# A change to a kernel

A Trainium2 kernel in raw Bass. Each change is traced through the code before it is run; then its result is given, and at the end why.

## The inputs

From the reference program:

~~~python
D_MODEL = 2048
BATCH = 1
SEQ = 256
DEPTH = 1
D_MIX = D_MODEL
SSD_WIDTH = D_MIX // 2
ATT_WIDTH = D_MIX - SSD_WIDTH
SSD_HEAD_DIM = 64
SSD_HEADS = SSD_WIDTH // SSD_HEAD_DIM
SSD_GROUPS = 2
SSD_STATE = 128
SSD_CHUNK = 128
CONV_WIDTH = 4
CONV_CH = SSD_WIDTH + 2 * SSD_GROUPS * SSD_STATE
ATT_HEAD_DIM = 64
ATT_HEADS = ATT_WIDTH // ATT_HEAD_DIM
ATT_KV_HEADS = 4
ATT_GROUP = ATT_HEADS // ATT_KV_HEADS
KV_WIDTH = ATT_KV_HEADS * ATT_HEAD_DIM
CMP_BLOCK = 32
CMP_STRIDE = 16
CMP_HIDDEN = 256
SEL_BLOCK = 64
N_SELECT = 16
WINDOW = 512
Q_BLOCK = 128
N_BRANCH = 3
ROPE_THETA = 500000.0
ROPE_DIM = ATT_HEAD_DIM // 4
D_FF = -((-8 * D_MODEL) // (3 * 256)) * 256
NORM_EPS = 1e-6
NEG_INF = -1e30
FORCE_SCORE = 1e4
IN_WIDTHS = (SSD_WIDTH, CONV_CH, SSD_HEADS, ATT_WIDTH, KV_WIDTH, KV_WIDTH, KV_WIDTH, KV_WIDTH, KV_WIDTH, KV_WIDTH, ATT_HEADS * N_BRANCH)
D_IN = sum(IN_WIDTHS)
D_MIX_2 = D_MODEL
D_FOX = D_MIX_2 // 2
D_HGRN = D_MIX_2 - D_FOX
FOX_HEADS = 8
def setup_inputs(seed=0):
    out = dict(first_inputs(seed))
    for name, value in second_inputs(seed + 1).items():
        if name != "x":
            out[name + "_2"] = value
    return out
def setup_inputs(seed=0):
    import zlib
    import numpy as np
    out = dict(_drawn_inputs(seed))
    spreads = {}
    factors = {'conv_b': 2.723,
     'cmp_pe_k': 8.0,
     'g_mix_pre_2': 2.698,
     'g_hgrn_out_2': 34.892,
     'g_mix_post_2': 32.732,
     'g_ffn_pre_2': 41.439,
     'conv_b_2': 40.329,
     'g_ffn_post_2': 187.303,
     'g_ple_in_2': 189.705,
     'g_ple_post_2': 200.0}
    for name, (base, spread) in spreads.items():
        noise = np.random.default_rng([zlib.crc32(name.encode()), seed]).standard_normal(out[name].shape)
        drawn = base * np.exp(spread * noise) if base else spread * noise
        out[name] = jnp.asarray(drawn.astype(out[name].dtype))
    for name, factor in factors.items():
        out[name] = (out[name] * factor).astype(out[name].dtype)
    return out
~~~

## The kernel

This version passes the check below. Parts that the changes do not touch are left out, as marked.

~~~python
from contextlib import ExitStack
import numpy as np
import concourse.bass as bass
from concourse import mybir
F32 = mybir.dt.float32
F32R = mybir.dt.float32r
U8 = mybir.dt.uint8
ALU = mybir.AluOpType
ACT = mybir.ActivationFunctionType
AX = mybir.AxisListType
ds = bass.ds
P = 128
TOK = 256
NT = TOK // P
D = 2048
KT = D // P
# ... lines 17 to 26 left out
CMP_BLOCK, CMP_STRIDE, CMP_HID = 32, 16, 256
NCMP = (TOK - CMP_BLOCK) // CMP_STRIDE + 1
# ... lines 29 to 51 left out
C_COS = C_CMP + NT * NCMP
# ... lines 53 to 60 left out
def constants():
# ... lines 62 to 70 left out
    for t in range(NT):
        pos = t * P + i
        end = np.arange(NCMP) * CMP_STRIDE + CMP_BLOCK - 1
        c[:, C_CMP + t * NCMP:C_CMP + (t + 1) * NCMP] = end[None, :] <= pos[:, None]
# ... lines 75 to 101 left out
def plan():
    full = lambda w, n: [(w, c * CW, CW) for c in range(n)]
    pairs = lambda a, b, off: [x for c in range(NFF) for x in ((a, c * CW, CW), (b, off + c * CW, CW))]
    table = [
        ("in1", [("w_in", c0, w) for c0, w in IN1], KT),
        ("out1", full("w_out", 4), KT),
        ("ffn1", pairs("w_gate", "w_up", 0), KT),
        ("down1", full("w_down", 4), FKT),
        ("in2", [("w_in_2", c0, w) for c0, w in IN2], KT),
        ("out2", full("w_out_2", 4), KT),
        ("ffn2", pairs("w_up_2", "w_up_2", FF), KT),
        ("down2", full("w_down_2", 4), FKT),
        ("proj", full("w_ple_proj_2", 4), PLE // P),
        ("ple", full("w_ple_gate_2", 4), KT),
# ... lines 116 to 124 left out
def two_blocks(nc, a, upto=99):
# ... lines 126 to 128 left out
    with ctx:
        def at(name, shape, dt, offset):
            size = int(np.prod(shape[1:])) * (1 if dt == U8 else 4)
            assert offset % 32 == 0 and offset + size <= nc.sbuf_usable_end, (name, offset + size)
            return nc.alloc_sbuf_tensor_at(name, shape, dt, offset=offset)
# ... lines 134 to 141 left out
        AH = at("AH", [P, KT, TOK], F32R, o_a)
        AL = at("AL", [P, KT, TOK], F32R, o_a + KT * TOK * 4)
# ... lines 144 to 147 left out
        o_c = o_a + 2 * KT * TOK * 4
        C = at("C", [P, C_N], F32, o_c)
# ... lines 150 to 160 left out
        SM = at("SM", [P, 16], F32, o_c)
        o_c += 64
        EPSC = at("EPSC", [P, 8], F32, o_c)
        o_c += 32
        PS = at("PS", [P, NT, 4], F32, o_c)
        o_c += 32
        GP = at("GP", [P, D], F32, o_c)
        o_gp = (o_c + 511) // 512 * 512
        o_b = o_gp + D * 4
        XN = at("XN", [P, NT, D], F32, o_b)
        OH2 = at("OH2", [P, KT, TOK], F32R, o_b + NT * D * 4)
        OL2 = at("OL2", [P, KT, TOK], F32R, o_b + NT * D * 4 + KT * TOK * 4)
        XT = at("XT", [P, NT, SSD_W], F32, o_gp)
        MF = at("MF", [P, len(LEVELS) * P], F32, o_gp)
        PCT = at("PCT", [P, 2, NT, 2, P], F32, o_gp)
        ZS = at("ZS", [P, NT, W_KS], F32, o_gp + 4096)
        QT = at("QT", [P, 8, TOK], F32, o_b)
        QU0 = at("QU0", [P, 4, TOK], F32, o_b + 4096)
        KTT = at("KTT", [P, 2, NKV, TOK], F32, o_b + 8192)
        M = at("M", [P, NT, SSD_H, P], F32, o_b)
        OHS = at("OHS", [P, 8, TOK], F32R, o_b)
        OLS = at("OLS", [P, 8, TOK], F32R, o_b + 8192)
        S = at("S", [P, 3, 2, 2, TOK], F32, o_b + 16384)
        PT = at("PT", [P, 2, 2, 4, P], F32, o_b + 28672)
        XD = at("XD", [P, NT, SSD_W], F32, o_b + 16384)
        XS = at("XS", [P, SSD_W], F32, o_b + 24576)
        STA = at("STA", [P, SSD_G, CW], F32, o_b + 28672)
        YOFF = at("YOFF", [P, SSD_W], F32, o_b + 32768)
        JUNK = at("JUNK", [P, NT, SSD_W], F32, o_b + 16384)
        OHA = at("OHA", [P, 8, TOK], F32R, o_b + 36864)
        OLA = at("OLA", [P, 8, TOK], F32R, o_b + 45056)
        W1K = at("W1K", [P, KT, CMP_HID], F32, o_b + 16384)
        W1V = at("W1V", [P, KT, CMP_HID], F32, o_b + 32768)
        KVD = at("KVD", [P, 2, NT, NKV, 2, HD], F32, o_b + 49152)
        KSD = at("KSD", [P, NT, NKV, 2, HD], F32, o_b + 49152)
        BD = at("BD", [P, NKV, 4, HD], F32, o_b + 53248)
        KFK = at("KFK", [P, KT, 60], F32, o_b + 57344)
        KFV = at("KFV", [P, KT, 60], F32, o_b + 61184)
# ... lines 199 to 205 stand in the diff
        HK = at("HK", [P, 2, 60], F32, o_x + 10368)
        W2K = at("W2K", [P, 2, 2, HD], F32, o_x + 4096)
        W2V = at("W2V", [P, 2, HD], F32, o_x + 5120)
        RK = at("RK", [P, 4, NKV, ROPE_HALF], F32, o_x + 5632)
        KCB = at("KCB", [P, NKV, 32], F32, o_x + 10880)
        CBM = at("CBM", [P, NT * SSD_G, P], F32, o_x + 9216)
        YS = at("YS", [P, NT, SSD_W], F32, o_x)
        BT = at("BT", [P, SSD_G, P], F32, o_x + 8192)
        o_z = o_x + 12416
        ZZ = at("ZZ", [P, NT, SSD_W], F32, o_z)
        VR = at("VR", [P, 6, P], F32, o_z)
        ZW = at("ZW", [P, NT, 2 * W_KW], F32, o_z)
        ZC = at("ZC", [P, NT, W_KC], F32, o_z + 3072)
        PC = at("PC", [P, NT, 8, 32], F32, o_z + 4480)
        AT = at("AT", [P, 224], F32, o_z + 6528)
        CX = at("CX", [P, 64], F32, o_z + 7424)
        CM = at("CM", [P, NT, NCMP], F32, o_z + 7680)
        o_q = o_z + 8192
        ZQ0 = at("ZQ0", [P, NT, W_Q], F32, o_q)
        ZQ1 = at("ZQ1", [P, NT, W_Q], F32, o_q + 4096)
        QU1 = at("QU1", [P, 4, TOK], F32, o_q)
        AL_ = at("AL_", [P, 2, 8, P], F32, o_q)
        SD = at("SD", [P, 16, 16], F32, o_q + 8192)
        in1_homes = [ZC[:], ZQ0[:], ZS[:], ZW[:, :, 0:W_KW], ZW[:, :, W_KW:2 * W_KW], ZQ1[:]]
        in1_homes += [ZX[:, :, i * W_XB:(i + 1) * W_XB] for i in (3, 2, 1, 0)] + [ZZ[:, :, 0:CW], ZZ[:, :, CW:2 * CW]]
        def in1_home(c):
            return in1_homes[c]
        GATES = ZW[:, :, O_GATE - O_KW:O_GATE - O_KW + 3 * NH]
        DTS = ZX[:, :, CONV1:CONV1 + SSD_H]
        NM, SUM = AT[:, 96:160], AT[:, 160:224]
        FH = at("FH", [P, FKT, TOK], F32R, o_b)
        FL = at("FL", [P, FKT, TOK], F32R, o_b + FKT * TOK * 4)
        SG = at("SG", [P, NT, CW], F32, o_gp)
        HT = at("HT", [P, NT, CW], F32, o_gp + 4096)
        UT = at("UT", [P, NT, CW], F32, o_gp)
        GC = at("GC", [P, 4, TOK], F32, o_gp + 4096)
        UC = at("UC", [P, 4, TOK], F32, o_b + 2 * FKT * TOK * 4)
        Z2 = at("Z2", [P, NT, D_IN2], F32, o_b)
# ... lines 244 to 267 left out
        GS = at("GS", [P, NT, CW], F32, o_b + NT * D * 4 + 2 * KT * TOK * 4)
        pg = ctx.enter_context(nc.psum_tensor("pg", [P, 4, CW], F32))
        pt = ctx.enter_context(nc.psum_tensor("pt", [P, 4, CW], F32))
# ... lines 271 to 279 left out
        bc_landed, p_landed, cmpw_landed, gain_landed = sem("bc_landed"), sem("p_landed"), sem("cmpw_landed"), sem("gain_landed")
# ... lines 281 to 289 left out
        kc_turned, kflat, hid_sum, hid_act = sem("kc_turned"), sem("kflat"), sem("hid_sum"), sem("hid_act")
# ... lines 291 to 305 left out
        q_turned, q_out, cs_sum, cs_ready, cs_exp = sem("q_turned"), sem("q_out"), sem("cs_sum"), sem("cs_ready"), sem("cs_exp")
# ... lines 307 to 339 left out
        def bc(ap, *shape):
            return ap.to_broadcast([P, *shape])
# ... lines 342 to 413 left out
        def _(pool):
# ... lines 415 to 434 left out
            def load_w1(w, dst, i, step):
                pool.wait_ge(step_used, step)
                rows = slice(i * (D // 4), (i + 1) * (D // 4))
                load(dst[:, 4 * i:4 * i + 4, :], a[w][0, rows].rearrange("(k p) n -> p k n", p=P), cmpw_landed)
            def twice(dst, z, c0):
                for t in range(NT):
                    for h in range(NKV):
                        src = z[:, t, c0 + h * HD:c0 + (h + 1) * HD].unsqueeze(1).to_broadcast([P, 2, HD])
# ... lines 443 to 445 left out
            def rope(z):
                for t in range(NT):
                    x = z[:, t, 0:NKV * HD].rearrange("p (h d) -> p h d", d=HD)
                    x1, x2 = x[:, :, 0:ROPE_HALF], x[:, :, ROPE_HALF:2 * ROPE_HALF]
                    cs = bc(C[:, C_COS + t * ROPE_HALF:C_COS + (t + 1) * ROPE_HALF].unsqueeze(1), NKV, ROPE_HALF)
                    sn = bc(C[:, C_SIN + t * ROPE_HALF:C_SIN + (t + 1) * ROPE_HALF].unsqueeze(1), NKV, ROPE_HALF)
# ... lines 452 to 461 left out
            if upto >= 2:
# ... lines 463 to 467 left out
                for i in range(4):
                    load_w1("cmp_w1_k", W1K, i, 10 + 2 * i)
                for i in range(4):
                    load_w1("cmp_w1_v", W1V, i, 18 + i)
                pool.wait_ge(step_used, 22)
                for i in range(2):
                    load(W2K[:, :, i, :], a["cmp_w2_k"][0].rearrange("(k p) n -> p k n", p=P), cmpw_landed)
                load(W2V[:], a["cmp_w2_v"][0].rearrange("(k p) n -> p k n", p=P), cmpw_landed)
# ... lines 476 to 505 left out
        def _(act):
# ... lines 507 to 514 left out
            def split(n, d=0, w=None):
# ... lines 516 to 521 left out
                A(whi[:, n % RING, 0:w], raw[:, n % RING, 0:w], ACT.Copy).then_inc(hi_ready, 1)
# ... lines 523 to 542 left out
            def evac_copy(dst, g, scale=1.0):
                def f(c, dc, used):
# ... lines 545 to 551 left out
                    A(dst[:, 0, ds(dc * CW + g["chunks"][c][1], w)], pg[:, b, 0:w], ACT.Copy, scale=scale).then_inc(chunk_out[0], 1)
                return f
            def evac_in1(c):
# ... lines 555 to 559 left out
                A(in1_home(c)[:, 0], in1_bank(c, 0)[:, 0:w], ACT.Copy, scale=SM[:, 4:5]).then_inc(chunk_out[0], 1)
# ... lines 561 to 577 left out
            def norm(i, src, n, junk, dst):
                squares(i, src, junk)
                take_root(i, n)
                if dst is not None:
                    act.wait_ge(rstd_ready, i + 1)
                    A(dst, src, ACT.Copy, scale=SM[:, 4:5]).then_inc(xn0, 1)
            def root_table():
                A(EPSC[:, 2:3], EPSC[:, 0:1], ACT.Sqrt)
            def prep(p, cols, hi, c, kt0=0):
                for g in (2 * c, 2 * c + 1):
                    act.wait_ge(turned, quarters(p) + g + 1)
                    src = pt[:, g % 4, :].rearrange("p (k n) -> p k n", k=2)
                    for k in range(2):
# ... lines 591 to 593 left out
                        ins = A(hi[:, kt - kt0, :], src[:, k, :], ACT.Copy, scale=sc)
# ... lines 595 to 597 left out
            def silu(k0, k1):
                act.wait_ge(cv_sum, 12 - k0)
                A(XC[:, k0:k1, :], XC[:, k0:k1, :], ACT.Silu).then_inc(cv_act, 1)
# ... lines 601 to 606 left out
            def z_gate(i):
                chunks_read(act, Z_IN + i)
                z = ZZ[:, :, i * CW:(i + 1) * CW]
                A(z, z, ACT.Silu).then_inc(z_silu, 1)
            def x_back(i):
                act.wait_ge(xt_turned, i + 1)
                act.wait_ge(consts_set, 3)
                if i:
                    A(BT[:].rearrange("p g n -> p (g n)"), pt[:, 2, 0:2 * P], ACT.Copy)
                A(XT[:, :, (1 - i) * CW:(2 - i) * CW], pt[:, 0:2, :], ACT.Copy).then_inc(xt_out, 1)
            def dt_exps():
                act.wait_ge(dt_u, 1)
                A(SD[:, 2:4, :], SD[:, 2:4, :], ACT.Exp, scale=-1.0).then_inc(dt_exp, 1)
                A(SD[:, 14, :], BV[:, B_ALOG:B_ALOG + 16], ACT.Exp).then_inc(dt_exp, 1)
            def dt_log():
                act.wait_ge(dt_u, 2)
                A(SD[:, 6:8, :], SD[:, 4:6, :], ACT.Ln).then_inc(dt_ln, 1)
            def decays():
                act.wait_ge(acum_ready, 1)
                A(SD[:, 11:13, :], SD[:, 11:13, :], ACT.Exp).then_inc(decay_col, 1)
            def seg_lower(n, h0, h1):
                t, g = n // 2, n % 2
                if n == 0 and h0 == 0:
                    act.wait_ge(adt_ready, 1)
                    act.wait_ge(q_turned, 10)
                if n >= 2:
                    act.wait_ge(seg_sum, n - 1)
                for h in range(h0, h1):
                    k = 8 * g + h
                    ins = A(AL_[:, g, h, :], C[:, C_LOW:C_LOW + P], ACT.Copy, scale=SD[:, 2 + t, k:k + 1])
                if h1 == 8:
                    ins.then_inc(seg_low, 1)
            def seg_decay(n):
                t, g = n // 2, n % 2
                act.wait_ge(seg_sum, n + 1)
                A(M[:, t, 8 * g:8 * g + 8, :], pt[:, 0:2, :].rearrange("p b (h n) -> p (b h) n", n=P), ACT.Exp).then_inc(seg_exp, 1)
            def states():
                act.wait_ge(st_sum, 1)
# ... lines 645 to 659 stand in the diff
                act.wait_ge(cmp_sum, 1)
                for e in range(2):
                    pr = slice(64 * e, 64 * e + 64)
                    A(KCB[pr, :, 16 * e:16 * e + NCMP], pt[pr, 1, 256:316].rearrange("p (h i) -> p h i", h=NKV), ACT.Copy)\
                        .then_inc(cmp_kv, 1)
            def q_copy(n):
                act.wait_ge(q_turned, n + 1)
                if n < 2:
                    dst, src = (QU0[:], QT[:, 0:4, :])[n], pt[:, 2 - 2 * n:4 - 2 * n, :].rearrange("p b (c n) -> p (b c) n", n=TOK)
                else:
                    x = (n - 2) % 4
                    dst, src = (QU1[:, x, :] if n < 6 else QT[:, 4 + x, :]), misc[:, 0:TOK]
                A(dst, src, ACT.Copy).then_inc(q_out, 1)
            def k_copy(b):
                act.wait_ge(k_turned, b + 1)
                A(KTT[:, b], pt[:, 2:4, :].rearrange("p b (c n) -> p (b c) n", n=TOK), ACT.Copy).then_inc(k_out, 1)
            def gate():
                chunks_read(act, GATE_IN)
                act.wait_ge(kc_turned, 4)
                A(AT[:, 0:96].rearrange("p (t g) -> p t g", t=2), GATES, ACT.Sigmoid).then_inc(gates, 1)
            def cs_soft(i):
                act.wait_ge(cs_ready, i + 1)
                A(SC[:], SC[:], ACT.Exp).then_inc(cs_exp, 1)
            def pc_copy(n):
                act.wait_ge(pc_turned, n + 1)
                if n == 0:
                    act.wait_ge(consts_set, 3)
                    A(PCT[:, 0].rearrange("p t k n -> p (t k n)"), pt[:, 2, :], ACT.Copy).then_inc(pct_ready, 1)
                else:
                    A(PCT[:, 1, n - 1].rearrange("p k n -> p (k n)"), misc[:, 0:TOK], ACT.Copy).then_inc(pct_ready, 1)
            def s_soft(u):
                nk = P * (1 + UNITS[u][1])
                act.wait_ge(s_max, u + 1)
                for j in range(4):
                    x = S[:, u % 3, j // 2, j % 2, 0:nk]
                    ins = A(x, x, ACT.Exp, bias=NM[:, 4 * u + j:4 * u + j + 1], scale=HD ** -0.5,
                            accum_out=SUM[:, 4 * u + j:4 * u + j + 1])
                ins.then_inc(s_exp, 1)
            def p_copy(v, kb):
# ... lines 699 to 701 left out
                A(PT[:, v % 2, kb], bank4(2), ACT.Copy).then_inc(p_out, 1)
            def o_high(v):
                b, t, kv = UNITS[v]
                act.wait_ge(o_sum, v + 1)
                A(OHA[:, 2 * kv:2 * kv + 2, t * P:(t + 1) * P], pt[:, 3, 0:TOK].rearrange("p (x n) -> p x n", x=2), ACT.Copy).then_inc(o_hi, 1)
# ... lines 707 to 813 left out
            def f1_hi(c, d):
                act.wait_ge(f_turned, c + d)
                A(FH[:, ds((d + c - 1) * 4, 4), :], pt[:, 0:2, :].rearrange("p b (c n) -> p (b c) n", n=TOK), ACT.Copy)\
                    .then_inc(f_hi, 1)
            def f1_silu(c, d):
# ... lines 819 to 824 left out
                for t in range(NT):
                    A(SG[:, t, :], pg[:, b + t, :], ACT.Silu, scale=SM[:, 4 + t:5 + t]).then_inc(chunk_out[t], 1)
            def f2_up(c, d):
# ... lines 828 to 830 left out
                A(UT[:, 0, :], pg[:, b, :], ACT.Copy, scale=SM[:, 4:5]).then_inc(chunk_out[0], 1)
                act.wait_ge(c_sum, 2 * c - 1 + d * 2)
                A(GC[:], GC[:], ACT.Silu).then_inc(c_silu, 1)
# ... lines 834 to 841 left out
            def f2_gate(c, d):
# ... lines 843 to 848 left out
                A(UT[:, 0, :], pg[:, b, :], ACT.Copy, scale=SM[:, 4:5]).then_inc(chunk_out[0], 1)
            def f2_hi(c, d):
                act.wait_ge(c_prod, c + d)
                A(FH[:, ds((d + c - 1) * 4, 4), :], UC[:], ACT.Copy).then_inc(f_hi, 1)
# ... lines 853 to 859 left out
            def fox_q():
                act.wait_ge(fq_turned, 1)
                A(QF[:], pt[:].rearrange("p b (c n) -> p (b c) n", n=TOK), ACT.Copy).then_inc(fq_out, 1)
# ... lines 863 to 867 left out
            def fox_sums():
                act.wait_ge(fc_sum, 1)
                A(CB[:], pt[:].rearrange("p b (c n) -> p (b c) n", n=TOK), ACT.Copy, scale=-1.0).then_inc(fc_out, 1)
            def fox(u):
# ... lines 872 to 879 left out
                if 1 <= u < 9:
# ... lines 881 to 884 left out
                    A(PF[:, (u - 1) % 2, :, 0:t + 1, :],
                      bank4(2).rearrange("p (j k) n -> p j k n", j=2)[:, :, 0:t + 1, :], ACT.Copy).then_inc(fp_out, 1)
# ... lines 887 to 895 left out
            def hgrn_sums():
                act.wait_ge(hc_sum, 1)
                A(CUM[:].rearrange("p t n -> p (t n)"), pt[:].rearrange("p b n -> p (b n)"), ACT.Copy).then_inc(hc_out, 1)
            def hgrn_q():
                act.wait_ge(hq_turned, 1)
                A(HQ[:].rearrange("p t n -> p (t n)"), pt[:].rearrange("p b n -> p (b n)"), ACT.Copy).then_inc(hq_out, 1)
# ... lines 902 to 914 left out
            def lv_copy(l):
                act.wait_ge(lv_sum, l + 2)
                b = lv_bank(l)
                if l == 0:
                    A(HX[:], pt[:, 0:2, :].rearrange("p b (h n) -> p (b h) n", n=P), ACT.Copy).then_inc(lv_copied, 1)
# ... lines 920 to 924 left out
                for m in range(64 // w):
                    r = slice(2 * w * m, 2 * w * m + w)
                    ins = A(dst[r, :, 2 * w * m + w:2 * w * (m + 1)], src[r, :, w * m:w * (m + 1)], ACT.Copy)
# ... lines 928 to 935 left out
            def hg_gate(i):
                chunks_read(act, G["in2"]["C"] + HG0_IN + i)
                x = Z2[:, :, O2_HG + i * CW:O2_HG + (i + 1) * CW]
                A(x, x, ACT.Silu).then_inc(hg_silu, 1)
            pre0 = lambda c: lambda: prep(0, lambda k: V_ATTN + k, AH, c)
            act.wait_ge(consts_set, 2)
            A(EPSC[:, 3:4], EPSC[:, 0:1], ACT.Copy)
# ... lines 943 to 1008 left out
            def p_parts():
                act.wait_ge(p_tr, 1)
                A(PH[:], pt[:, 3, :].rearrange("p (k n) -> p k n", k=2), ACT.Copy).then_inc(p_hi, 1)
# ... lines 1012 to 1025 left out
            def e_copy(c):
                act.wait_ge(step_used, p0["N"] + c + 1)
                for t in range(NT):
                    A(E[:, t, c * CW:(c + 1) * CW], e_bank(c, t), ACT.Copy).then_inc(e_out, 1)
# ... lines 1030 to 1080 left out
        def _(dve):
# ... lines 1082 to 1210 left out
            def kv_flat(b):
                dst, pe_ = (KFK, V_PEK) if b < 2 else (KFV, V_PEV)
                h0 = 2 * (b % 2)
                dve.wait_ge(kc_turned, 4)
                for l in range(2):
                    pr = slice(64 * l, 64 * l + 64)
                    src = pt[pr, b, :].rearrange("p (h a t l) -> p l h t a", h=2, l=2, t=8)[:, l]
                    for th in range(2):
                        for h in range(2):
                            o = dst[pr, 8 * th:8 * th + 8, (h0 + h) * NCMP:(h0 + h + 1) * NCMP]
                            pe2 = VT[pr, pe_ + 8 * th:pe_ + 8 * th + 8].unsqueeze(2).to_broadcast([64, 8, NCMP])
                            ins = V.tensor_tensor(o, src[:, h, :, th:th + NCMP], pe2, ALU.add)
# ... lines 1223 to 1234 left out
            def dt_abs():
                dve.wait_ge(bc_landed, 80)
                chunks_read(dve, XB_IN)
                bias = bc(BV[:, B_DT:B_DT + 16].unsqueeze(1), 2, 16)
# ... lines 1239 to 1246 left out
            def dt_rest():
# ... lines 1248 to 1257 left out
                V.tensor_tensor(dt2(2), dt2(4), bc(SD[:, 14, :].unsqueeze(1), 2, 16), ALU.mult).then_inc(adt_ready, 1)
# ... lines 1259 to 1264 left out
            def c_by_b():
                dve.wait_ge(cb_sum, 1)
                V.tensor_tensor(CBM[:], bank4(3), bc(C[:, C_TRI:C_TRI + P].unsqueeze(1), 4, P), ALU.mult).then_inc(cb_masked, 1)
            def decayed(n):
# ... lines 1269 to 1272 left out
                V.tensor_tensor(m, m, bc(CBM[:, 2 * t + g, :].unsqueeze(1), 8, P), ALU.mult).then_inc(m_ready, 1)
            def x_by_dt(i):
# ... lines 1275 to 1277 left out
                V.tensor_tensor(x(XD), x(XT), bc(SD[:, 0:2, 8 * g:8 * g + 8].unsqueeze(3), 2, 8, HD), ALU.mult).then_inc(xd_ready, 1)
            hd = lambda z: z.rearrange("p (h d) -> p h d", d=HD)
            def x_decayed():
                dve.wait_ge(xd_ready, 2)
                dve.wait_ge(decay_col, 1)
                V.tensor_tensor(hd(XS[:]), hd(XD[:, 0, :]), bc(SD[:, 11, :].unsqueeze(2), 16, HD), ALU.mult).then_inc(xs_ready, 1)
            def y_skip(t):
                link(V.tensor_tensor(hd(YS[:, t, :]), hd(XT[:, t, :]), bc(BV[:, B_DSK:B_DSK + 16].unsqueeze(2), 16, HD), ALU.mult))
# ... lines 1286 to 1291 left out
            def y_off():
                dve.wait_ge(yo_sum, 1)
                link(V.tensor_tensor(hd(YOFF[:]), pt[:, 2:4, :].rearrange("p b (h d) -> p (b h) d", d=HD),
                                     bc(SD[:, 12, :].unsqueeze(2), 16, HD), ALU.mult))
# ... lines 1296 to 1298 left out
            def cmp_values():
                dve.wait_ge(cmp_sum, 1)
                for h in range(NKV):
                    V.tensor_tensor(BD[:, h, :, :], bc(pt[:, 2, h * HD:(h + 1) * HD].unsqueeze(1), 4, HD),
                                    bc(C[:, C_BLK:C_BLK + 4].unsqueeze(2), 4, HD), ALU.mult).then_inc(cmp_kv, 1)
            def cmp_masks():
# ... lines 1305 to 1307 left out
                link(V.tensor_scalar(CM[:].rearrange("p t n -> p (t n)"), C[:, C_CMP:C_CMP + NT * NCMP], 1.0, 1e30, ALU.subtract, ALU.mult))
            def rope(i):
# ... lines 1310 to 1312 left out
                turn = lambda o: bc(C[:, o:o + NT * ROPE_HALF].rearrange("p (t d) -> p t d", t=NT).unsqueeze(2), NT, 8, ROPE_HALF)
# ... lines 1314 to 1321 left out
            def cs_scores(i):
                dve.wait_ge(cs_sum, i + 1)
                src = (pt[:, 0, 0:TOK], misc[:, 0:TOK])[i].rearrange("p (t h i) -> p t h i", t=NT, i=16)[:, :, :, 0:NCMP]
                for t in range(NT):
                    ins = V.scalar_tensor_tensor(SC[:, t], src[:, t], HD ** -0.5, bc(CM[:, t].unsqueeze(1), 8, NCMP), ALU.mult, ALU.add)
# ... lines 1327 to 1329 left out
                V.tensor_tensor(flat, flat, bc(CX[:, 0:16].unsqueeze(2), 16, NCMP), ALU.subtract).then_inc(cs_ready, 1)
            def cs_probs(i):
# ... lines 1332 to 1337 left out
                link(V.tensor_tensor(flat, flat, bc(CX[:, 16:32].unsqueeze(2), 16, NCMP), ALU.mult))
                if i:
                    dve.wait_ge(pc_turned, 1)
                m = bc(C[:, C_CMP:C_CMP + NT * NCMP].rearrange("p (t n) -> p t n", t=NT).unsqueeze(2), NT, 8, NCMP)
                V.tensor_tensor(PC[:, :, :, 0:NCMP], SC[:], m, ALU.mult).then_inc(pc_ready, 1)
            def s_masks(u):
# ... lines 1344 to 1350 left out
                mask = C[:, C_ZC + (0 if t else P):C_ZC + 2 * P].unsqueeze(1).unsqueeze(1)
# ... lines 1352 to 1356 left out
            def s_scale(v):
# ... lines 1358 to 1367 left out
                V.tensor_tensor(x, x, bc(co.unsqueeze(2), 4, nk), ALU.mult).then_inc(s_scaled, 1)
# ... lines 1369 to 1522 left out
            def fox_abs():
                chunks_read(dve, G["in2"]["C"] + F_IN)
                v, e = SF_[:, 0:16], SF_[:, 16:32]
                b8 = bc(BV[:, B_BF:B_BF + 8].unsqueeze(1), 2, 8)
# ... lines 1527 to 1535 left out
            def fox(u):
                if u == 0:
                    dve.wait_ge(fc_out, 1)
                if u < 8:
# ... lines 1540 to 1548 left out
                    link(V.tensor_tensor(y, y, bc(C[:, C_ZC + P:C_ZC + 2 * P].unsqueeze(1), 2, P), ALU.add))
# ... lines 1550 to 1552 left out
                if u >= 2:
# ... lines 1554 to 1558 left out
                    V.tensor_tensor(YF[:, t, hp * 256:(hp + 1) * 256].rearrange("p (j n) -> p j n", j=2),
                                    pt[:, 3, 0:256].rearrange("p (j n) -> p j n", j=2),
                                    bc(SF_[:, 100:102].unsqueeze(2), 2, P), ALU.mult).then_inc(fo_out, 1)
# ... lines 1562 to 1574 left out
            def lv_differ(l):
                if l == 0:
# ... lines 1577 to 1579 left out
                    link(V.tensor_tensor(x0, c0[:, :, 63:64].to_broadcast([P, 16, 64]), c0, ALU.subtract))
                    x0, c0 = (y[:, 0].rearrange("p (h a n) -> p h a n", h=8, a=2) for y in (LG[0], CUM))
                    V.tensor_tensor(x0[:, :, 0, :], x0[:, :, 0, :], c0[:, :, 1, 63:64].to_broadcast([P, 8, 64]), ALU.add)
                    x1, c1 = (y[:, 1].rearrange("p (h a n) -> p h a n", h=8, a=2) for y in (LG[0], CUM))
                    V.tensor_tensor(x1[:, :, 1, :], c1[:, :, 1, :], c1[:, :, 0, 63:64].to_broadcast([P, 8, 64]), ALU.add).then_inc(lv_diff, 1)
# ... lines 1585 to 1587 left out
                ref = c[:, :, :, 0, b - 1:b].to_broadcast([P, NT, W2 // (2 * b), b])
# ... lines 1589 to 1607 left out
            def lv_diagonal():
# ... lines 1609 to 1611 left out
                mask = bc(MK[:, 7 * P:8 * P].unsqueeze(1), 8, P)
# ... lines 1613 to 1615 left out
            def lv_take(l):
# ... lines 1617 to 1624 left out
                V.copy_predicated(dst, bc(mask.unsqueeze(1), 16, n, b), src).then_inc(lv_taken, 1)
            def ho_gain():
                for t in range(NT):
                    dve.wait_ge(ho_out, t + 1)
                    V.tensor_tensor(heads(YO)[:, t], ho_banks(t), bc(BV[:, B_GO:B_GO + P].unsqueeze(1), 8, P), ALU.mult)\
# ... lines 1630 to 1633 left out
            def ho_norm():
# ... lines 1635 to 1637 left out
                r = HN[:, 0:16].rearrange("p (t h) -> p t h", t=2).unsqueeze(3).to_broadcast([P, NT, 8, P])
# ... lines 1639 to 1646 left out
            def vectors():
# ... lines 1648 to 1651 left out
                g = VT[:, V_GMIX:V_GMIX + KT]
                V.tensor_tensor(g, g, VT[:, V_FIN:V_FIN + KT], ALU.mult).then_inc(vec_ready, 1)
# ... lines 1654 to 1790 left out
        def _(pe):
            mm, tr = nc.tensor.matmul, nc.tensor.transpose
            no = lambda *_: None
            def step(n, d, b, kt0, w, first, last, hi=AH, lo=AL):
                pe.wait_ge(lo_ready, n + 1 + d)
                for k in range(SK):
                    wh = whi[:, n % RING, k * w:(k + 1) * w]
                    wl = wlo[:, n % RING, k * w:(k + 1) * w]
                    for t in range(NT):
# ... lines 1800 to 1802 left out
                        mm(o, xh, wh, start=first and k == 0, stop=False)
                        mm(o, xh, wl, start=False, stop=False)
                        ins = mm(o, xl, wh, start=False, stop=last and k == SK - 1)
# ... lines 1806 to 1822 left out
            def last_two(n, b, kt0, hi, lo):
                for t in range(NT):
                    o = pg[:, b + t, :]
                    for i in range(2):
                        if t == 0:
                            pe.wait_ge(lo_ready, n + i + 1)
                        for k in range(SK):
# ... lines 1830 to 1833 left out
                            mm(o, xh, wh, start=False, stop=False)
                            mm(o, xh, wl, start=False, stop=False)
                            ins = mm(o, xl, wh, start=False, stop=i == 1 and k == SK - 1)
# ... lines 1837 to 1840 left out
            def step_in1(n):
# ... lines 1842 to 1844 left out
                for t in range(NT):
# ... lines 1846 to 1848 left out
                    for k in range(SK):
# ... lines 1850 to 1853 left out
                        mm(o, xh, wh, start=j == 0 and k == 0, stop=False)
                        mm(o, xh, wl, start=False, stop=False)
                        ins = mm(o, xl, wh, start=False, stop=j == 7 and k == SK - 1)
                ins.then_inc(step_used, 1)
            def turn(p, src, c):
                for g in (2 * c, 2 * c + 1):
                    if g >= 4:
                        pe.wait_ge(a_lo, quarters(p) + g - 3)
                    for k in range(2):
                        for t in range(NT):
                            ins = tr(pt[:, g % 4, (2 * k + t) * P:(2 * k + t + 1) * P], src(2 * g + k, t), ident)
# ... lines 1865 to 1902 left out
            def kv_turn():
                pe.wait_ge(vec_ready, 3)
                pe.wait_ge(kv_twice, 1)
                for b in range(4):
                    for h in range(2):
                        for t in range(NT):
                            src = KVD[:, b // 2, t, 2 * (b % 2) + h].rearrange("p a d -> p (a d)")
                            ins = tr(pt[:, b, h * TOK + t * P:h * TOK + (t + 1) * P], src, ident)
                    ins.then_inc(kc_turned, 1)
            def q_half(z, b):
                for x in range(4):
                    for t in range(NT):
                        ins = tr(pt[:, b + x // 2, (x % 2) * TOK + t * P:(x % 2) * TOK + (t + 1) * P], z[:, t, x * P:(x + 1) * P], ident)
                ins.then_inc(q_turned, 1)
            def q_first():
                chunks_read(pe, Q0_IN)
                pe.wait_ge(kflat, 4)
                q_half(ZQ0, 2)
            def q_rotated():
                pe.wait_ge(roped, 1)
                q_half(ZQ0, 0)
            def q_tile(n):
                x = n % 4
                if n == 0:
                    chunks_read(pe, Q1_IN)
                if n == 4:
                    pe.wait_ge(roped, 2)
                    pe.wait_ge(cs_read, 2)
                pe.wait_ge(q_out, 2 + n)
                for t in range(NT):
                    ins = tr(misc[:, t * P:(t + 1) * P], ZQ1[:, t, x * P:(x + 1) * P], ident)
                ins.then_inc(q_turned, 1)
            def k_turn(b):
                pe.wait_ge(k_twice, b + 1)
                if b == 0:
                    pe.wait_ge(q_out, 1)
                else:
                    pe.wait_ge(cmp_kv, 6)
                for kv in range(NKV):
                    for t in range(NT):
# ... lines 1943 to 1961 stand in the diff
                pe.wait_ge(k_out, 1)
                for m in range(2):
                    mm(pt[:, 1, 256:316], W2K[:, m].rearrange("p a d -> p (a d)"), HK[:, m, :], start=m == 0, stop=m == 1)
                for h in range(NKV):
                    for m in range(2):
                        ins = mm(pt[:, 2, h * HD:(h + 1) * HD], HV[:, m, h].rearrange("p g i -> p (g i)"), W2V[:, m, :],
                                 start=m == 0, stop=m == 1)
                ins.then_inc(cmp_sum, 1)
            def cs(i):
                if i == 0:
                    pe.wait_ge(cmp_kv, 6)
                else:
                    pe.wait_ge(q_out, 6)
                dst, q = ((pt[:, 0, 0:TOK], QU0), (misc[:, 0:TOK], QU1))[i]
                for t in range(NT):
                    for x in range(4):
                        c0 = t * P + x * 32
                        ins = mm(dst[:, c0:c0 + 32], q[:, x, t * P:(t + 1) * P], KCB[:, 2 * i + x // 2, :], start=True, stop=True)
                ins.then_inc(cs_sum, 1)
            def pc_turn(i, ts, dst):
                pe.wait_ge(pc_ready, i + 1)
                if i:
                    pe.wait_ge(q_out, 10)
                    pe.wait_ge(pct_ready, 1 + ts[0])
                else:
                    pe.wait_ge(k_out, 2)
                for n, t in enumerate(ts):
                    for k in range(2):
                        c0 = (2 * n + k) * P
                        ins = tr(dst[:, c0:c0 + P], PC[:, t, 4 * k:4 * k + 4, :].rearrange("p h i -> p (h i)"), ident)
                ins.then_inc(pc_turned, 1)
            def scores(u):
                b, t, kv = UNITS[u]
                nk = P * (1 + t)
                if u == 0:
                    pe.wait_ge(cs_read, 1)
                    pe.wait_ge(q_out, 2)
                    pe.wait_ge(k_out, 1)
# ... lines 2000 to 2003 left out
                if kv >= 2:
                    pe.wait_ge(q_out, 4 + 2 * kv)
                for x in range(2):
                    for e in range(2):
                        pr = slice(64 * e, 64 * e + 64)
                        ins = mm(pt[:, e, x * nk:(x + 1) * nk], QT[pr, 2 * kv + x, t * P:(t + 1) * P], KTT[pr, b, kv, 0:nk],
                                 start=True, stop=True)
                ins.then_inc(s_sum, 1)
            def p_turn(v, kb):
# ... lines 2013 to 2018 left out
                for j in range(4):
                    ins = tr(pt[:, 2, j * P:(j + 1) * P], S[:, v % 3, j // 2, j % 2, kb * P:(kb + 1) * P], ident)
                ins.then_inc(p_turned, 1)
            def p_values(v):
# ... lines 2023 to 2028 left out
                for kb in range(1 + t):
                    for e in range(2):
                        ins = mm(dst[64 * e:64 * e + 64, :], o[0][:, kb, o[1] + kv * HD:o[1] + (kv + 1) * HD],
                                 PT[:, v % 2, kb, 2 * e:2 * e + 2, :].rearrange("p x n -> p (x n)"),
                                 start=b == 0 and kb == 0, stop=b == 1 and kb == t)
                if b == 0:
                    pe.wait_ge(pct_ready, 1 if kv < 2 else 3)
                    for j in range(4):
                        e, x = j % 2, j // 2
                        ins = mm(dst[64 * e:64 * e + 64, x * P:(x + 1) * P], BD[:, kv, j, :], PCT[:, kv // 2, t, kv % 2, :],
                                 start=False, stop=False)
                ins.then_inc(o_sum, 1)
            def conv_turn(i):
# ... lines 2042 to 2055 left out
                for t in range(NT):
                    ins = tr(dst[:, t * P:(t + 1) * P], ZX[:, t, kt * P:(kt + 1) * P], ident)
                ins.then_inc(cv_turned, 1)
            def a_sums():
                pe.wait_ge(adt_ready, 1)
                pe.wait_ge(cv_sum, 5)
                for t in range(NT):
                    mm(misc[:, 16 * t:16 * t + 16], tri, SD[:, 2 + t, :], start=True, stop=True)
                mm(misc[:, 32:48], ONES[:], SD[:, 2, :], start=True, stop=True).then_inc(acum_sum, 1)
            def segments(n):
# ... lines 2066 to 2071 left out
                for h in range(8):
                    ins = mm(pt[:, h // 4, (h % 4) * P:(h % 4 + 1) * P], AL_[:, g, h, :], tri, start=True, stop=True)
                ins.then_inc(seg_sum, 1)
            def c_by_b():
                pe.wait_ge(cv_act, 1)
                pe.wait_ge(cv_sum, 10)
                for t in range(NT):
                    for g in range(SSD_G):
                        ins = mm(pt[:, 3, (2 * t + g) * P:(2 * t + g + 1) * P], XC[:, 8 + g, t * P:(t + 1) * P],
                                 XC[:, 10 + g, t * P:(t + 1) * P], start=True, stop=True)
                ins.then_inc(cb_sum, 1)
            def x_back(i):
                if i == 0:
                    pe.wait_ge(seg_exp, 4)
                else:
                    pe.wait_ge(cv_act, 2)
                    pe.wait_ge(xt_out, 1)
                    pe.wait_ge(cv_sum, 12)
                    for g in range(SSD_G):
                        tr(pt[:, 2, g * P:(g + 1) * P], XC[:, 8 + g, 0:P], ident)
                for t in range(NT):
                    for k in range(4):
                        ins = tr(pt[:, t, k * P:(k + 1) * P], XC[:, 4 - 4 * i + k, t * P:(t + 1) * P], ident)
                ins.then_inc(xt_turned, 1)
            def diagonal(t):
                pe.wait_ge(m_ready, 2 * t + 2)
                if t == 0:
                    pe.wait_ge(xd_ready, 2)
                    pe.wait_ge(xt_out, 2)
                else:
                    pe.wait_ge(yd_read, 1)
                for h in range(SSD_H):
                    ins = mm(pt[:, h // 8, (h % 8) * HD:(h % 8 + 1) * HD], M[:, t, h, :], XD[:, t, h * HD:(h + 1) * HD],
                             start=True, stop=True)
                ins.then_inc(yd_sum, 1)
            def states():
                pe.wait_ge(xs_ready, 1)
                pe.wait_ge(cb_masked, 1)
                for g in range(SSD_G):
                    ins = mm(pt[:, 2 + g, :], BT[:, g, :], XS[:, g * CW:(g + 1) * CW], start=True, stop=True)
                ins.then_inc(st_sum, 1)
            def y_off():
                pe.wait_ge(st_ready, 1)
                for g in range(SSD_G):
                    ins = mm(pt[:, 2 + g, :], XC[:, 10 + g, P:TOK], STA[:, g, :], start=True, stop=True)
                ins.then_inc(yo_sum, 1)
            def ssd_tiles(k, t):
                return YS[:, t, k * P:(k + 1) * P]
            def side(n):
                if n == 10:
                    vectors()
                if n == 13:
                    kv_turn()
                if n == 18:
# ... lines 2126 to 2133 stand in the diff
                    hid_turn()
                if n == 37:
                    cmp()
                if n == 39:
                    k_turn(1)
                if n == 40:
                    cs(0)
                if n == 45:
                    pc_turn(0, (0, 1), pt[:, 2, :])
                if 50 <= n <= 53:
                    q_tile(n - 50)
                if n == 55:
                    cs(1)
                if 57 <= n <= 60:
                    q_tile(n - 53)
                if n in (61, 62):
                    pc_turn(1, (n - 61,), misc)
                for u in range(16):
                    s = unit_step(u)
                    if n == s:
                        scores(u)
                    if n == s + 5 and UNITS[u][1]:
                        p_turn(u, 0)
                    if n == s + 6:
                        p_turn(u, UNITS[u][1])
                    if n == s + 7:
                        p_values(u)
                if n == 73:
                    a_sums()
                if n in SEG_STEPS:
                    segments(SEG_STEPS.index(n))
                for i in range(12):
                    if n == CONV_STEPS[i]:
                        conv_turn(i)
                if n == 84:
                    c_by_b()
                    x_back(0)
                if n == 88:
# ... lines 2172 to 2190 left out
            def f1_turn(c, d):
# ... lines 2192 to 2194 left out
                for k in range(4):
                    for t in range(NT):
                        ins = tr(pt[:, k // 2, (k % 2) * TOK + t * P:(k % 2) * TOK + (t + 1) * P], HT[:, t, k * P:(k + 1) * P], ident)
# ... lines 2198 to 2207 left out
            def f2_turn(b0, nth):
                for k in range(4):
                    for t in range(NT):
                        ins = tr(pt[:, b0 + k // 2, (k % 2) * TOK + t * P:(k % 2) * TOK + (t + 1) * P], UT[:, t, k * P:(k + 1) * P], ident)
# ... lines 2212 to 2246 left out
            def turn_part(p, g):
                if g >= 4:
                    pe.wait_ge(a_lo, quarters(p) + g - 3)
                for k in range(2):
                    for t in range(NT):
                        ins = tr(pt[:, g % 4, (2 * k + t) * P:(2 * k + t + 1) * P], h_tiles(2 * g + k, t), ident)
# ... lines 2253 to 2265 left out
            def fox_q():
# ... lines 2267 to 2269 left out
                for h in range(8):
                    for t in range(NT):
                        ins = tr(pt[:, h // 2, (h % 2) * TOK + t * P:(h % 2) * TOK + (t + 1) * P], Z2[:, t, h * P:(h + 1) * P], ident)
                ins.then_inc(fq_turned, 1)
            def fox_k():
                chunks_read(pe, G["in2"]["C"] + K_IN)
                pe.wait_ge(fq_out, 1)
                for h in range(8):
                    for t in range(NT):
                        ins = tr(pt[:, h // 2, (h % 2) * TOK + t * P:(h % 2) * TOK + (t + 1) * P],
                                 Z2[:, t, O2_K + h * P:O2_K + (h + 1) * P], ident)
                ins.then_inc(fq_turned, 1)
            def fox_sums(h0):
                pe.wait_ge(fk_out, 1)
                pe.wait_ge(lf_ready, 2)
                for h in range(h0, h0 + 4):
                    l0, l1 = (bc(SF_[:, 32 + 8 * t + h:33 + 8 * t + h], P) for t in range(NT))
                    o = pt[:, h // 2, (h % 2) * TOK:(h % 2 + 1) * TOK]
                    mm(o[:, 0:P], l0, tri, start=True, stop=True)
                    mm(o[:, P:TOK], l0, ONES[:], start=True, stop=False)
                    ins = mm(o[:, P:TOK], l1, tri, start=False, stop=True)
                if h0:
                    ins.then_inc(fc_sum, 1)
            def fox(u):
# ... lines 2294 to 2299 left out
                if u < 8:
# ... lines 2301 to 2304 left out
                    for j in range(2):
                        h = 2 * hp + j
                        ins = mm(pt[:, u % 2, j * nk:(j + 1) * nk], QF[:, h, t * P:(t + 1) * P], KF2[:, h, 0:nk], start=True, stop=True)
                    ins.then_inc(fs_sum, 1)
                if 1 <= u <= 8:
# ... lines 2310 to 2313 left out
                    for j in range(2):
                        for kb in range(1 + t):
                            ins = tr(pt[:, 2, (2 * j + kb) * P:(2 * j + kb + 1) * P], SF[:, (u - 1) % 2, j, kb * P:(kb + 1) * P], ident)
                    ins.then_inc(fp_turned, 1)
                if u >= 2:
# ... lines 2319 to 2323 left out
                    for j in range(2):
                        o = O2_V + (2 * hp + j) * P
                        for kb in range(1 + t):
                            ins = mm(pt[:, 3, j * P:(j + 1) * P], PF[:, v % 2, j, kb, :], Z2[:, kb, o:o + P],
# ... lines 2328 to 2331 left out
            def hgrn_sums():
                pe.wait_ge(hg_lf, 2)
                for t in range(NT):
                    for h in range(8):
                        c0 = O2_HF + h * P
                        ins = mm(head_place(t, h), Z2[:, t, c0:c0 + P], tri64, start=True, stop=True)
                ins.then_inc(hc_sum, 1)
            def hgrn_k():
                pe.wait_ge(hc_out, 1)
                for t in range(NT):
                    for h in range(8):
                        ins = tr(head_place(t, h), KB[:, t, h * P:(h + 1) * P], ident)
                ins.then_inc(hk_turned, 1)
            def hgrn_q():
                chunks_read(pe, G["in2"]["C"] + HQ_IN)
                pe.wait_ge(hk_out, 1)
                for t in range(NT):
                    for h in range(8):
                        ins = tr(head_place(t, h), Z2[:, t, O2_HQ + h * P:O2_HQ + (h + 1) * P], ident)
                ins.then_inc(hq_turned, 1)
            def lv_diagonal():
                pe.wait_ge(hq_out, 1)
                for t in range(NT):
                    for h in range(8):
                        ins = mm(head_place(t, h), HKT[:, t, h * P:(h + 1) * P], HQ[:, t, h * P:(h + 1) * P], start=True, stop=True)
                ins.then_inc(lv_sum, 1)
            def lv_level(l):
# ... lines 2359 to 2365 left out
                if l == 0:
                    for h in range(8):
                        ins = mm(head_place(0, h), LG[0][:, 0, h * P:(h + 1) * P], LG[0][:, 1, h * P:(h + 1) * P], start=True, stop=True)
                else:
                    b = LEVELS[l - 1]
                    for t in range(NT):
                        for h in range(8):
                            g = LG[l % 2][:, t, h * P:(h + 1) * P]
                            ins = mm(pt[:, lv_bank(l) + t, h * 64:(h + 1) * 64], g, g.rearrange("p (m a b) -> p m a b", a=2, b=b)[:, :, 1, :],
                                     start=True, stop=True)
                ins.then_inc(lv_sum, 1)
            def hgrn_out():
# ... lines 2378 to 2380 left out
                for t in range(NT):
                    for h in range(8):
                        v = [Z2[:, i, O2_HI + h * P:O2_HI + (h + 1) * P] for i in range(NT)]
                        if t:
                            mm(head_place(t, h), HX[:, h, :], v[0], start=True, stop=False)
                        ins = mm(head_place(t, h), HS[:, t, h * P:(h + 1) * P], v[t], start=not t, stop=True)
# ... lines 2387 to 2389 left out
            tr(pg[:, 0, 0:16], VR[0:16, 0, :], C[0:16, 0:16]).then_inc(vec_turned, 1)
            def vectors():
                pe.wait_ge(vec_landed, 14 * 16)
                tr(pt[:, 0, 0:116], VR[0:116, 0, :], C[0:116, 0:116])
                tr(pt[:, 0, 116:196], VR[0:80, 1, :], C[0:80, 0:80])
                for j in range(4):
                    ins = tr(pt[:, 1, 88 * j:88 * j + 88], VR[0:88, 2 + j, :], C[0:88, 0:88])
# ... lines 2397 to 2454 left out
            def turn_p(c):
                def before(j):
                    if c == 1 and j == 1:
                        pe.wait_ge(p_landed, 16)
                        for k in range(2):
                            for t in range(NT):
                                ins = tr(pt[:, 3, (2 * k + t) * P:(2 * k + t + 1) * P], PIN[:, t, k * P:(k + 1) * P], ident)
# ... lines 2462 to 2467 left out
            def proj(c):
# ... lines 2469 to 2472 left out
                for k in range(SK):
                    wh = whi[:, n % RING, k * CW:(k + 1) * CW]
                    wl = wlo[:, n % RING, k * CW:(k + 1) * CW]
                    for t in range(NT):
# ... lines 2477 to 2479 left out
                        mm(o, xh, wh, start=k == 0, stop=False)
                        mm(o, xh, wl, start=False, stop=False)
                        ins = mm(o, xl, wh, start=False, stop=k == SK - 1)
# ... lines 2483 to 2515 left out
def at_step(n):
    return divmod(n, KT // SK)
# ... lines 2518 to 2545 left out
~~~

## The check

Each version is built for the chip and then run in the instruction-level simulator with its race detector on. The run must end, and the outputs must be finite and agree with the reference within bounds. A version can fail by a data race, a semaphore race, a deadlock, NaN or inf, wrong values, a read of memory that it has not written, or a refusal by the build. The simulator fills memory that was never written with NaN and refuses most reads of bytes that still belong to an earlier tile.

## Change 1, to the kernel above

~~~diff
--- before.py
+++ after.py
@@ -199,7 +199,7 @@
         XC = at("XC", [P, CK1, TOK], F32, o_b + 53248)
         o_x = o_b + 65536
         ZX = at("ZX", [P, NT, 4 * W_XB], F32, o_x)
-        HT_ = at("HT_", [P, 2 * CMP_HID], F32, o_x)
+        HT_ = at("HT_", [P, CMP_HID], F32, o_x)
         RT = at("RT", [P, 4, NT, 8, ROPE_HALF], F32, o_x + 2048)
         HV = at("HV", [P, 2, NKV, 4, 32], F32, o_x + 6272)
         SC = at("SC", [P, NT, 8, NCMP], F32, o_x + 6272)
@@ -645,15 +645,16 @@
                 A(STA[:], pt[:, 2:4, :], ACT.Copy).then_inc(st_ready, 1)
             def hid_silu():
                 act.wait_ge(hid_sum, 1)
-                A(HT_[0:60, :], pt[0:60, 0, :], ACT.Silu).then_inc(hid_act, 1)
+                A(HT_[0:60, :], pt[0:60, 0, 0:CMP_HID], ACT.Silu)
+                A(HT_[64:124, :], pt[64:124, 0, 0:CMP_HID], ACT.Silu).then_inc(hid_act, 1)
             def hid_out():
                 act.wait_ge(hid_turned, 1)
-                hid = pt[:, 1, 0:256].rearrange("p (b c) -> p b c", c=64)
-                A(HK[:], hid[:, 0:2, 0:60], ACT.Copy).then_inc(hid_act, 1)
+                hid_k, hid_v = (pt[:, b, 0:P].rearrange("p (m c) -> p m c", c=64) for b in (1, 0))
+                A(HK[:], hid_k[:, :, 0:60], ACT.Copy).then_inc(hid_act, 1)
                 act.wait_ge(zeroed, 2)
                 for m in range(2):
                     for h in range(NKV):
-                        x = hid[:, 2 + m, h * NCMP:(h + 1) * NCMP].unsqueeze(1).to_broadcast([P, 4, NCMP])
+                        x = hid_v[:, m, h * NCMP:(h + 1) * NCMP].unsqueeze(1).to_broadcast([P, 4, NCMP])
                         ins = A(HV[:, m, h, :, 0:NCMP], x, ACT.Copy)
                 ins.then_inc(hid_act, 1)
             def cmp_keys():
@@ -1943,19 +1944,18 @@
                         src = KSD[:, t, kv].rearrange("p a d -> p (a d)")
                         ins = tr(pt[:, 2 + kv // 2, (kv % 2) * TOK + t * P:(kv % 2) * TOK + (t + 1) * P], src, ident)
                 ins.then_inc(k_turned, 1)
-            def hidden(i):
-                if i == 0:
-                    pe.wait_ge(cmpw_landed, 16 * 11)
-                    pe.wait_ge(q_out, 2)
-                w, x = ((W1K, KFK), (W1V, KFV))[i]
+            def hidden():
+                pe.wait_ge(cmpw_landed, 16 * 11)
+                pe.wait_ge(q_out, 2)
                 for k in range(KT):
-                    ins = mm(pt[0:60, 0, i * CMP_HID:(i + 1) * CMP_HID], x[:, k, :], w[:, k, :], start=k == 0, stop=k == KT - 1)
-                if i:
-                    ins.then_inc(hid_sum, 1)
+                    mm(pt[0:60, 0, 0:CMP_HID], KFK[:, k, :], W1K[:, k, :], start=k == 0, stop=k == KT - 1)
+                    ins = mm(pt[64:124, 0, 0:CMP_HID], KFV[:, k, :], W1V[:, k, :], start=k == 0, stop=k == KT - 1)
+                ins.then_inc(hid_sum, 1)
             def hid_turn():
                 pe.wait_ge(hid_act, 1)
                 for i in range(4):
-                    ins = tr(pt[:, 1, i * 64:i * 64 + 60], HT_[0:60, i * P:(i + 1) * P], C[0:60, 0:60])
+                    r = slice(64 * (i // 2), 64 * (i // 2) + 60)
+                    ins = tr(pt[:, 1 - i // 2, (i % 2) * 64:(i % 2) * 64 + 60], HT_[r, (i % 2) * P:(i % 2 + 1) * P], C[r, r])
                 ins.then_inc(hid_turned, 1)
             def cmp():
                 pe.wait_ge(hid_act, 3)
@@ -2126,8 +2126,8 @@
                     q_first()
                 if n == 21:
                     q_rotated()
-                if n in (28, 29):
-                    hidden(n - 28)
+                if n == 29:
+                    hidden()
                 if n == 31:
                     k_turn(0)
                 if n == 35:
~~~

### Trace

1. Diff, hunk by hunk.
 - `HT_` at `o_x` shrinks from 512 to 256 fp32 per partition (2048 to 1024 bytes).
 - `hid_silu` makes two Silu writes: rows 0:60 and rows 64:124, both from bank 0 of `pt`, columns 0:256. Only the second increments `hid_act`.
 - `hid_out` takes the key half from bank 1, columns 0:128, and the value half from bank 0, columns 0:128.
 - `hidden(i)` becomes `hidden()`: 16 trips over k, alternating a key matmul into `pt[0:60, 0, 0:256]` and a value matmul into `pt[64:124, 0, 0:256]`. There is one `hid_sum` increment.
 - `hid_turn` transposes i=0,1 from rows 0:60 into bank 1, and i=2,3 from rows 64:124 into bank 0, with identity `C[r, r]`.
 - `side` calls `hidden()` at n=29 only.

2. Do the interleaved accumulation groups clear each other? k=0: key matmul start=True, M=60 from partition 0, which is quadrants 0 and 1. Then value matmul start=True, M=60 from partition 64, which is quadrants 2 and 3. k=1 to 14 accumulate and k=15 stops. The Trainium skill's PSUM page puts the cleared region at the bank times the quadrants written, ⌈60/32⌉·32 = 64 partitions from the start, so partitions 0..63 and 64..127. The value start leaves the key bits alone. Inactive rows 60..63 and 124..127 are never read: Silu reads 0:60 and 64:124. Independent groups.

3. Operand legality in `hidden`. `KFK[:, k, :]` is [128, 60] and `W1K[:, k, :]` is [128, 256], both F32 from partition 0. The output is [60, 256] at partition 64, 1024 bytes of one bank. Column position 64 with 60 columns fits in 64..127. `p_values` has the same geometry (`dst[64 * e:64 * e + 64, :]`, F32 operands, start at kb=0 for both e, in one bank). Both matmuls use all 128 rows, so they are different column tiles, not row tiles, and may share a bank.

4. Waits of `hidden`. Old `hidden(0)` at n=28 held `cmpw_landed` 176 and `q_out` 2; the new one at n=29 holds both. Loads: 4 W1K + 4 W1V + 2 W2K + 1 W2V = 11, and 11·16 = 176. The last load gate is `step_used` 22, reached well before step 29, so no cycle forms. `q_out` 2 means `q_copy(1)` has read banks 0 and 1 after `q_rotated`. KFK and KFV are complete through `kflat` 4, awaited on the same queue in `q_first` at n=18.

5. Does moving the key read from 28 to 29 expose W1K or KFK? The printed load gates are for filling them, not for reusing them. S overlaps W1K, BD lies below KFK, and XC overlaps both KF buffers. The value half was already read at 29 and `hid_sum` was raised only after it, so a consumer ordered by that event covers both. BD occupies `o_b`+53248 to 57344 (4·4·64·4 = 4096), ending where KFK starts. S and XC are written by score and conv work placed much later. PE then passes `cmp` at 37, which depends on `hid_act` 3.

6. `hid_silu`. It waits `hid_sum` 1, raised by the last value matmul. Matmuls complete in program order, so the k=15 key matmul has landed too. Two ACTIVATEs follow: input and output both start at 0, then both at 64, with 60 partitions each. The increment sits on the second. Does it cover the first? ScalarE is strict FIFO and the increment fires at the later instruction's completion; `cmp` and `x_back` rely on the same form with several copies and one increment. Totals of `hid_act`: 1 after Silu, 2 after HK, 3 after HV. `hid_turn` wants 1 and `cmp` wants 3, unchanged.

7. HT_ bytes. Reads `(i % 2) * P` to +128 cover columns 0:128 and 128:256, all written on rows 0:60 and 64:124. The buffer ends at `o_x`+1024; RT starts at +2048. New in use: rows 64:124 of those 1024 bytes. Overlapping ZX and YS tiles span all 128 partitions, so their order against HT_ already had to cover rows 0:60 at the same addresses. ZX slice 0 is the ninth-or-later home, well after step 35.

8. Transposes. i=0: r=0:60, out `pt[:, 1, 0:60]`. i=1: out `pt[:, 1, 64:124]`. i=2: r=64:124, bank 0, columns 0:60. i=3: bank 0, columns 64:124. Each input is [60, 128] and the output is [128, 60]. Identity `C[64:124, 64:124]` starts at partition 64 like its partner. Is it an identity block? The constants' line is left out, but `C[0:116, 0:116]`, already used as identity in `vectors`, shows a diagonal from origin reaching 115; the remaining 8 rows belong to `ident`, which serves 128-partition transposes. Row position 64 with an output of 128 partitions is also the shape of `scores` (`QT[pr, ...]` for e=1).

9. Row tiles colliding in one bank? Rows 0:60 and rows 64:124 are different row tiles and could run at once, which the PSUM page says raises a collision if they share a bank. Here row tile 0 writes only bank 1 and row tile 64 only bank 0: `1 - i // 2` gives 1,1,0,0. Two transposes in the same row tile follow each other.

10. Bank 0 is reused for value transposes. The former content, hidden sums, is read by both Silus; `hid_act` 1 precedes `hid_turn`. The next bank 0 writer is `cs(0)` at n=40, behind `cmp_kv` 6 (2 from `cmp_keys` + 4 from `cmp_values`), which follow `cmp_sum`, which follows `hid_act` 3, raised by the last read of bank 0. `k_turn` between them uses banks 2 and 3. `cmp` writes bank 1 columns 256:316 and bank 2 after `hid_act` 3, so no ScalarE read of bank 1 is live.

11. `hid_out` indexing. `(p (m c))` with c=64 gives m=2. `hid_k[:, :, 0:60]` is [128, 2, 60], matching HK. `hid_v[:, m, h*15:(h+1)*15]` stays below 60; NCMP=15. Value m=0 is i=2 and m=1 is i=3, as `HV[:, m]` expects. Columns 60:64 are not read. `hid_turned` is raised by i=3, after i=0..2.

12. Weighing. Values, counts and regions all match the old computation. The riskiest new access is the value transposes into bank 0 from row tile 64; it is closed by `1 - i // 2` separating banks, `pe.wait_ge(hid_act, 1)` before, and the `hid_act` 3 to `cmp_kv` 6 chain after. The residual risk is in left-out reuse gates. The forecast is that the version passes.

Verdict before the run: it passes the check (chance of passing: 90 in 100).

### Result

The version passed the check. It also gave the right result on a Trainium2 chip.

## Why change 1 passed

A near version failed with a data race:

~~~text
PsumBankConflict: PSUM bank conflict (core 0): PE WRITE(pt) and the earlier PE WRITE(pt) both use PSUM bank 5, partitions 0-31, and nothing orders them: the earlier instruction is PE instruction #533 and engine PE is only synchronized with PE instructions through #495. PSUM collision: two Tensor Engine matmuls from different row tiles (stationary operands at SBUF partitions 0 and 64, tiling mode 64x128) write the same PSUM bank quadrant (partitions 0-127 and 0-127) without ordering. The PE array runs different row tiles of one tiling mode concurrently; on trn2 this is NRT error 1004 (PSUM_COLLISION) at 4 or more fp32 columns per matmul and silently wrong sums at 1-2 columns.
[cut]
~~~

From that version to this one:

~~~diff
--- before.py
+++ after.py
@@ -650,10 +650,10 @@
             def hid_out():
                 act.wait_ge(hid_turned, 1)
-                hid = pt[:, 1, 0:256].rearrange("p (b c) -> p b c", c=64)
-                A(HK[:], hid[:, 0:2, 0:60], ACT.Copy).then_inc(hid_act, 1)
+                hid_k, hid_v = (pt[:, b, 0:P].rearrange("p (m c) -> p m c", c=64) for b in (1, 0))
+                A(HK[:], hid_k[:, :, 0:60], ACT.Copy).then_inc(hid_act, 1)
                 act.wait_ge(zeroed, 2)
                 for m in range(2):
                     for h in range(NKV):
-                        x = hid[:, 2 + m, h * NCMP:(h + 1) * NCMP].unsqueeze(1).to_broadcast([P, 4, NCMP])
+                        x = hid_v[:, m, h * NCMP:(h + 1) * NCMP].unsqueeze(1).to_broadcast([P, 4, NCMP])
                         ins = A(HV[:, m, h, :, 0:NCMP], x, ACT.Copy)
                 ins.then_inc(hid_act, 1)
@@ -1956,5 +1956,5 @@
                 for i in range(4):
                     r = slice(64 * (i // 2), 64 * (i // 2) + 60)
-                    ins = tr(pt[:, 1, i * 64:i * 64 + 60], HT_[r, (i % 2) * P:(i % 2 + 1) * P], C[r, r])
+                    ins = tr(pt[:, 1 - i // 2, (i % 2) * 64:(i % 2) * 64 + 60], HT_[r, (i % 2) * P:(i % 2 + 1) * P], C[r, r])
                 ins.then_inc(hid_turned, 1)
             def cmp():
~~~

`hid_turn` is the riskiest place. `HT_` now holds keys on rows 0:60 and values on rows 64:124, so its four transposes run in two row tiles, with nothing between them on PE. The PSUM page states that different row tiles may not access one bank at the same time and that software must prevent it.

`pt[:, 1 - i // 2, ...]` gives banks 1, 1, 0, 0 for i = 0..3, so each row tile has its own bank. `hid_out` follows with `for b in (1, 0)`. Bank 0 is free by then: both Silus read it before `hid_act` reaches 1, which `hid_turn` awaits.

The near version wrote all four results to `pt[:, 1, i * 64:i * 64 + 60]`. The message names PE against PE, stationary operands at partitions 0 and 64, and bank 5, which is likely `pt` bank 1 behind the four banks of `pg`. The pair is likely one of i = 0, 1 against one of i = 2, 3.

The matmuls of `hidden` do share bank 0. They contract over all 128 rows and differ only in column tile, with outputs 0:60 and 64:124. Each start therefore clears bits in its own two quadrants, so the interleaved groups stay intact.

The trace in hindsight. The forecast was right. Step 9 decided it: it worked out 1, 1, 0, 0 and named the collision that the near version's message reports. Steps 2, 3 and 10 closed the shared bank, the column tiles and the reuse of bank 0. Recounting 11·16 = 176, 2 + 4 = 6 for `cmp_kv`, BD's 4096 bytes and NCMP = 15 agrees. 

Step 8 inferred an identity block from `C[0:116, 0:116]` and `ident`, whose definitions are left out. Steps 5 and 7 leaned on partly unseen ordering for reused bytes. The simulator's pass settles those doubts for its check, and the chip gave the right result.

To carry over. When operands are moved to other SBUF partitions so that small transposes or matmuls fall into different row tiles of one tiling mode, check that those that nothing orders on PE write different PSUM banks or different quadrants of a bank. Column tiles contracting over all 128 rows may share a bank if their outputs lie in different quadrants.
